# Reordering of the start-up phase: constant columns, first modulation row, first-chunk normalisation and transposes, and their PSUM banks

A Trainium2 kernel in raw Bass, reviewed for correctness before it was run.

## The reference

~~~python
import jax, jax.numpy as jnp
from jax import lax
import numpy as np
D_MODEL = 1024
BATCH = 1
SEQ = 256
DEPTH = 1
DEC_BATCH = 1
DEC_SEQ = 2048
PAST_LEN = 256
GRID_W = 64
N_HEADS_A = 8
HEAD_DIM = 64
W_A = N_HEADS_A * HEAD_DIM
W_B = 512
CONV_K = 31
CONV_PAD = CONV_K // 2
WIN_R_MAX = 8
WIN_C = 16
EPS = 1e-6
PROJ_SPLITS = (W_A, 2 * W_A, 3 * W_A, 4 * W_A, 4 * W_A + 2 * W_B, 4 * W_A + 3 * W_B)
D_IN = 4 * W_A + 3 * W_B + 2 * D_MODEL
kernel_name = "gated_natten_conformer_prefix_diffusion"
def rmsnorm(x, g):
    xf = x.astype(jnp.float32)
    y = xf * lax.rsqrt(jnp.mean(xf * xf, axis=-1, keepdims=True) + EPS)
    return (y * g.astype(jnp.float32)).astype(x.dtype)
def layernorm(x, g, b):
    xf = x.astype(jnp.float32)
    mu = jnp.mean(xf, axis=-1, keepdims=True)
    var = jnp.mean(jnp.square(xf - mu), axis=-1, keepdims=True)
    y = (xf - mu) * lax.rsqrt(var + EPS)
    return (y * g.astype(jnp.float32) + b.astype(jnp.float32)).astype(x.dtype)
def context_attention(q, k, v):
    s = jnp.einsum('bqhd,bkhd->bhqk', q, k).astype(jnp.float32) * (HEAD_DIM ** -0.5)
    p = jax.nn.softmax(s, axis=-1).astype(v.dtype)
    o = jnp.einsum('bhqk,bkhd->bqhd', p, v)
    return o.reshape(q.shape[0], q.shape[1], W_A)
def neighbourhood_attention(q, k, v, ck, cv, table):
    B, L, H, Dh = q.shape
    rows = L // GRID_W
    wr = min(WIN_R_MAX, rows)
    r = jnp.arange(rows)
    r0 = jnp.clip(r - wr // 2, 0, rows - wr)
    band = r0[:, None] + jnp.arange(wr)[None, :]
    cq = jnp.arange(GRID_W)
    c0 = jnp.clip(cq - WIN_C // 2, 0, GRID_W - WIN_C)
    col_ok = (cq[None, :] >= c0[:, None]) & (cq[None, :] < c0[:, None] + WIN_C)
    dr = band - r[:, None] + (WIN_R_MAX - 1)
    dc = jnp.clip(cq[None, :] - cq[:, None] + (WIN_C - 1), 0, 2 * WIN_C - 2)
    bias = table[:, dr[:, None, :, None], dc[None, :, None, :]]
    qg = q.reshape(B, rows, GRID_W, H, Dh)
    kb = k.reshape(B, rows, GRID_W, H, Dh)[:, band]
    vb = v.reshape(B, rows, GRID_W, H, Dh)[:, band]
    scale = Dh ** -0.5
    s_win = jnp.einsum('brchd,brkwhd->bhrckw', qg, kb).astype(jnp.float32) * scale
    s_win = s_win + bias.astype(jnp.float32)[None]
    s_win = jnp.where(col_ok[:, None, :], s_win, -jnp.inf)
    s_win = s_win.reshape(B, H, rows, GRID_W, wr * GRID_W)
    s_ctx = jnp.einsum('brchd,bshd->bhrcs', qg, ck).astype(jnp.float32) * scale
    p = jax.nn.softmax(jnp.concatenate([s_win, s_ctx], axis=-1), axis=-1).astype(v.dtype)
    p_win = p[..., :wr * GRID_W].reshape(B, H, rows, GRID_W, wr, GRID_W)
    p_ctx = p[..., wr * GRID_W:]
    o = jnp.einsum('bhrckw,brkwhd->brchd', p_win, vb) + jnp.einsum('bhrcs,bshd->brchd', p_ctx, cv)
    return o.reshape(B, L, H * Dh)
def conv_branch(glu, dw_w, dw_b, ln_g, ln_b):
    a, b = jnp.split(glu, 2, axis=-1)
    u = a * jax.nn.sigmoid(b)
    u = lax.conv_general_dilated(u, dw_w[:, None, :], window_strides=(1,),
                                 padding=[(CONV_PAD, CONV_PAD)],
                                 dimension_numbers=('NWC', 'WIO', 'NWC'),
                                 feature_group_count=W_B) + dw_b
    return jax.nn.silu(layernorm(u, ln_g, ln_b))
def mixer_layer(x, mod, rms_g, w_in, b_in, dw_w, dw_b, ln_g, ln_b, w_proj_a, w_proj_b, w_out, attend):
    shift, scale, gate = jnp.split(mod, 3, axis=-1)
    h = rmsnorm(x, rms_g) * (1 + scale) + shift
    q, k, v, z_a, glu, z_b, gates = jnp.split(h @ w_in + b_in, PROJ_SPLITS, axis=-1)
    B, L, _ = x.shape
    q = q.reshape(B, L, N_HEADS_A, HEAD_DIM)
    k = k.reshape(B, L, N_HEADS_A, HEAD_DIM)
    v = v.reshape(B, L, N_HEADS_A, HEAD_DIM)
    y_a = attend(q, k, v) * jax.nn.silu(z_a)
    y_b = conv_branch(glu, dw_w, dw_b, ln_g, ln_b) * jax.nn.silu(z_b)
    g_a, g_b = jnp.split(jax.nn.sigmoid(gates), 2, axis=-1)
    m = g_a * (y_a @ w_proj_a) + g_b * (y_b @ w_proj_b)
    return x + gate * (m @ w_out), k, v
def setup_inputs(seed: int = 0) -> dict:
    key = jax.random.key(seed)
    ks = jax.random.split(key, 20)
    n = jax.random.normal
    f32 = jnp.float32
    return {
        "x_prompt": n(ks[0], (BATCH, SEQ, D_MODEL), f32),
        "x_sample": n(ks[1], (DEC_BATCH, DEC_SEQ, D_MODEL), f32),
        "cache_k": n(ks[2], (DEC_BATCH, DEPTH, PAST_LEN, N_HEADS_A, HEAD_DIM), f32),
        "cache_v": n(ks[3], (DEC_BATCH, DEPTH, PAST_LEN, N_HEADS_A, HEAD_DIM), f32),
        "c": n(ks[4], (DEC_BATCH, D_MODEL), f32),
        "c_ctx": n(ks[5], (D_MODEL,), f32),
        "rms_g": 1.0 + 0.1 * n(ks[6], (DEPTH, D_MODEL), f32),
        "w_ada": 0.5 * D_MODEL ** -0.5 * n(ks[7], (DEPTH, D_MODEL, 3 * D_MODEL), f32),
        "b_ada": 0.01 * n(ks[8], (DEPTH, 3 * D_MODEL), f32),
        "w_in": D_MODEL ** -0.5 * n(ks[9], (DEPTH, D_MODEL, D_IN), f32),
        "b_in": 0.01 * n(ks[10], (DEPTH, D_IN), f32),
        "rel_bias": 0.1 * n(ks[11], (DEPTH, N_HEADS_A, 2 * WIN_R_MAX - 1, 2 * WIN_C - 1), f32),
        "dw_w": CONV_K ** -0.5 * n(ks[12], (DEPTH, CONV_K, W_B), f32),
        "dw_b": 0.01 * n(ks[13], (DEPTH, W_B), f32),
        "ln_g": 1.0 + 0.1 * n(ks[14], (DEPTH, W_B), f32),
        "ln_b": 0.01 * n(ks[15], (DEPTH, W_B), f32),
        "w_proj_a": W_A ** -0.5 * n(ks[16], (DEPTH, W_A, D_MODEL), f32),
        "w_proj_b": W_B ** -0.5 * n(ks[17], (DEPTH, W_B, D_MODEL), f32),
        "w_out": D_MODEL ** -0.5 * n(ks[18], (DEPTH, D_MODEL, D_MODEL), f32),
        "final_g": 1.0 + 0.1 * n(ks[19], (D_MODEL,), f32),
    }
def reference(x_prompt, x_sample, cache_k, cache_v, c, c_ctx, rms_g, w_ada, b_ada, w_in, b_in,
              rel_bias, dw_w, dw_b, ln_g, ln_b, w_proj_a, w_proj_b, w_out, final_g):
    x = x_prompt
    ks, vs = [], []
    for l in range(DEPTH):
        mod_ctx = jax.nn.silu(c_ctx) @ w_ada[l] + b_ada[l]
        x, k, v = mixer_layer(x, mod_ctx, rms_g[l], w_in[l], b_in[l], dw_w[l], dw_b[l], ln_g[l], ln_b[l],
                              w_proj_a[l], w_proj_b[l], w_out[l], context_attention)
        ks.append(k)
        vs.append(v)
    y_prompt = rmsnorm(x, final_g)
    state_k = jnp.stack(ks, axis=1)
    state_v = jnp.stack(vs, axis=1)
    z = x_sample
    for l in range(DEPTH):
        mod_lat = (jax.nn.silu(c) @ w_ada[l] + b_ada[l])[:, None, :]
        attend = lambda q, k, v, l=l: neighbourhood_attention(q, k, v, cache_k[:, l], cache_v[:, l], rel_bias[l])
        z, _, _ = mixer_layer(z, mod_lat, rms_g[l], w_in[l], b_in[l], dw_w[l], dw_b[l], ln_g[l], ln_b[l],
                              w_proj_a[l], w_proj_b[l], w_out[l], attend)
    y_sample = rmsnorm(z, final_g)
    return (y_prompt, y_sample, state_k, state_v)
_drawn_inputs = setup_inputs
def setup_inputs(seed=0):
    import zlib
    import numpy as np
    out = dict(_drawn_inputs(seed))
    spreads = {}
    factors = {'cache_k': 8.0,
     'cache_v': 7.398,
     'b_ada': 4.474,
     'b_in': 6.309,
     'rel_bias': 64.0,
     'dw_b': 8.0,
     'ln_g': 7.644,
     'ln_b': 64.0}
    for name, (base, spread) in spreads.items():
        noise = np.random.default_rng([zlib.crc32(name.encode()), seed]).standard_normal(out[name].shape)
        drawn = base * np.exp(spread * noise) if base else spread * noise
        out[name] = __import__('jax').numpy.asarray(drawn.astype(out[name].dtype))
    for name, factor in factors.items():
        out[name] = (out[name] * factor).astype(out[name].dtype)
    return out
~~~

## The kernel before

This version passed the check below.

Parts that the change does not touch are left out, as marked.

~~~python
from contextlib import ExitStack
import numpy as np
import concourse.bass as bass
from concourse import mybir
F32 = mybir.dt.float32
F32R = mybir.dt.float32r
BF16 = mybir.dt.bfloat16
ALU = mybir.AluOpType
ACT = mybir.ActivationFunctionType
AX_X = mybir.AxisListType.X
ds = bass.ds
P = 128
D = 1024
KC = D // P
LAT, CTX = 2048, 256
TOK = LAT + CTX
HEADS, DH = 8, 64
WA = WB = 512
TAPS, PAD = 31, 15
GRID, ROWS = 64, 32
WIN_R, WIN_C = 8, 16
EPS = 1e-6
# ... lines 23 to 27 left out
D_IN = G0 + 2 * D
R_BIN, R_DWB, R_LNG, R_LNB, R_RMS, R_BADA, R_C = 0, 44, 48, 52, 56, 64, 88
R_END = R_C + 2 * KC
CHUNKS = [(0, 512), (512, 512), (1024, 512), (1536, 512), (LAT, CTX)]
H = KC // 2
STEPS = [(c, k) for c in (0, 1, 4, 2, 3) for k in range(KC)]
STEP_AT = {s: i for i, s in enumerate(STEPS)}
TURNED_BY = [11, 12, 13, 14, 15, 16, 16, 16, 16]
GROUP_A = GROUP_B = None
HT_W = 8
RMS = [(0, 0, 2), (0, 2, 2), (1, 0, 2), (1, 2, 2), (4, 0, 2), (2, 0, 2), (2, 2, 2), (3, 0, 2), (3, 2, 2)]
RMS_AT = {(c, first): j for j, (c, first, _) in enumerate(RMS)}
OP_AT = {"A11": 0, "A12": 1, "S2": 2, "S1": 3, "S3": 4, "S4": 5, "A22": 6}
W_AT = {"B11": 0, "B21": 1, "T2": 2, "T1": 3, "T3": 4, "T4": 5, "B22": 6}
FACTORS = {"P1": ("A11", "B11"), "P2": ("A12", "B21"), "P6": ("S2", "T2"), "Q5": ("S1", "T1"), "P7": ("S3", "T3"),
           "P4": ("A22", "T4"), "Q3": ("S4", "B22")}
W_GROUPS = [(0, 2), (2, 4), (4, 6), (6, 7)]
GROUP_OF = {"P1": 1, "P2": 1, "P6": 2, "Q5": 2, "P7": 3, "P4": 3, "Q3": 4}
PART = {"C11": (0, 0), "C12": (1, 0), "C21": (0, 1), "C22": (1, 1)}
# ... lines 47 to 58 left out
FIRST, SECOND = pair_list()
PAIRS = FIRST + SECOND
NQ1, NQ = len(FIRST), len(PAIRS)
LAST_A, LAST_B = NQ - 2, NQ - 1
GLU_AT = [q for q, (kind, _, _) in enumerate(PAIRS) if kind == "glu"]
UNITS = [(0, 0), (1, 0), (2, 0), (0, 1), (1, 1), (2, 1), (3, 1), (3, 0)]
U1W, U2W = 2 * PAD + 1024 - PAD, 2 * PAD + 1024 + PAD + CTX + PAD
C1W, C2W = U1W - 2 * PAD, U2W - 2 * PAD
U_CTX = 2 * PAD + 1024 + PAD
# ... lines 68 to 101 left out
BLOCKS, CUNITS = context_list()
NB = len(BLOCKS)
CU_AT = {u: i for i, u in enumerate(CUNITS)}
ORDER = product_order()
CU0 = len(UNITS) + 7 * NQ1
MM_AT = {p: len(UNITS) + i + 1 + (len(CUNITS) if p[1] >= NQ1 else 0) for i, p in enumerate(ORDER)}
BLOCK_UNIT = [CU_AT[kind, n] for n, (kind, _) in enumerate(BLOCKS)]
CU_BANK = [(0, 2, 1, 3)[i % 4] for i in range(len(CUNITS))]
SLOT_OF_BLOCK = [(0, 5, 6, 1, 2, 3, 4)[n % 7] for n in range(36)] + [5, 6, 1, 2, 0, 4, 3, 5]
SLOT_BEFORE = [max([m for m in range(n) if SLOT_OF_BLOCK[m] == s], default=None) for n, s in enumerate(SLOT_OF_BLOCK)]
LOAD_AFTER = {n: [m for m in range(NB) if SLOT_BEFORE[m] == n] for n in range(NB)}
LAST_USE = {s: max(n for n in range(NB) if SLOT_OF_BLOCK[n] == s) for s in range(7)}
HALF_SLOTS = [0, 1, 6, 7, 4, 5, 2, 3, 8, 9]
# ... lines 115 to 145 left out
ACT_AT, SUM_AT = ({u: i + 1 for i, u in enumerate(seq)} for seq in copy_order())
def low_on_pool(q):
    return q >= 2 and q != NQ1 and PAIRS[q][0] != "q"
LOW_AT, DVE_LOWS, POOL_LOWS = {}, [0], [0]
# ... lines 150 to 208 left out
ROLES = {"q": ("hi", "lo"), "k": ("full", "hi", "lo"), "sk": ("out",), "ck": ("hi", "lo"), "v": ("full",), "sv": ("out",),
# ... lines 210 to 235 left out
def modulation(nc, io, cst, hT_hi, hT_lo):
    pl = front_plan()
    cx = context_plan([pl.at_context[s] for s in (5, 6, 7)])
    io.gate = nc.dram_tensor("gate_rows_dram", (2, D), F32, kind="Internal").ap()
    io.q_rows = nc.dram_tensor("q_rows", (HEADS, 2, DH, TOK), F32, kind="Internal").ap()
    io.k_hi, io.k_lo = (nc.dram_tensor(f"k_{h}_rows", (WA, KW), F32, kind="Internal").ap() for h in ("hi", "lo"))
    io.z_rows = nc.dram_tensor("z_rows", (HEADS, 2, DH, TOK // 2), F32, kind="Internal").ap()
    io.u_ctx = nc.dram_tensor("glu_context", (WB, CTX), F32, kind="Internal").ap()
    io.mem = mem = nc.sbuf_base - 2 * KC * HT_W * 4 - 4 * D
    io.stack = ctx = ExitStack()
    sem = lambda n: ctx.enter_context(nc.semaphore(n))
    def put(name, shape, at, dtype=F32):
        return nc.alloc_sbuf_tensor_at(name, shape, dtype, offset=mem + at)
    OP, HB = 16384, 8192
    WB_AT = [7 * OP, 7 * OP + 28672]
    RAW_AT = WB_AT[1] + 28672
    OUT_AT = RAW_AT + 8192
    HI_AT = OUT_AT + 5 * 2048
    ACC_AT = HI_AT + 3 * 2048
    U_AT = ACC_AT + 5248
    SQ_AT = U_AT + 5376
    SMALL_AT = SQ_AT + 2048
# ... lines 258 to 294 left out
    scale1, bias1 = put("scale1", [P, KC, 2], OUT_AT + 1024), put("scale_bias1", [P, KC], OUT_AT + 1024 + 64)
    taps = put("tap_rows", [P, P], OUT_AT + 1536)
    ada_row = put("ada_row", [P, 2, 512], OUT_AT + 2048)
    silu_wide, fold = put("silu_wide", [P, KC, 32], OUT_AT + 6144), put("fold_rows", [P, 2], OUT_AT + 7168)
    table_pad = put("table_pad", [HEADS, BT], U_AT)
    wada = [put(f"w_ada{i}", [P, 2, KC, 256], OP * o) for i, o in enumerate((4, 5, 6, 4))]
    wgate = put("w_gate", [P, KC, 256], HI_AT)
    gacc, grow = put("gate_acc", [P, 2, 256], HI_AT + 8192), put("gate_row", [1, 2, 256], HI_AT + 10240)
    gbias = put("gate_bias", [1, D], HI_AT + 12288)
    io.banks = banks = ctx.enter_context(nc.psum_tensor("banks", [P, 8, 512], F32))
    Z = banks[:, 4]
    ps_acc = banks[:, 5:8].rearrange("p a n -> p (a n)")
    ps_rows, ps_taps, ps_c = banks[:, 5, 0:R_C], banks[:, 6, 0:4 * TAPS], banks[:, 7, 0:2 * KC]
    ps_sum = [banks[:, 3], banks[:, 4]]
    ps_ada = [a.rearrange("p (h m g) -> p h m g", m=2, g=2) for a in (banks[:, 3, 0:8], banks[:, 4, 0:8])]
    ps_gate = banks[:, 7]
    start_in, rows_in = sem("start_in"), sem("rows_in")
    x_sem = {(c, f): sem(f"x_in{c}_{f}") for c, f in ((0, 0), (0, 2), (1, 0), (1, 2), (4, 0))}
    dve_set, tab_move = sem("constants_set"), sem("bias_table_moved")
    ada_in, gate_in, gb_in = [sem(f"weights_in{i}") for i in range(8)], sem("gate_in"), sem("gate_bias_in")
    cols_done, ada_out, ada_mm, ada_sum = sem("columns_done"), sem("rows_out"), sem("ada_turned"), sem("ada_sum")
    sq_done, rms_done, xn_done = sem("sq_done"), sem("rms_done"), sem("xn_done")
    tr_done, hf_done, hi_done, lo_done = sem("tr_done"), sem("hf_done"), sem("h_hi_done"), sem("h_lo_done")
    s_sum, s_hid, s_lod = sem("s_sums"), sem("s_hi_done"), sem("s_lo_done")
    w_in, w_t, w_hid, w_lod, w_low = sem("w_in"), sem("w_sums"), sem("w_hi_done"), sem("w_lo_done"), sem("w_lo_pool")
# ... lines 320 to 328 left out
    F_W, F_ONE, F_TR = 4, len(UNITS), 3
# ... lines 330 to 349 left out
    def slot_ap(q, part):
        return stg[:, c_slot(q, part)]
    def x_tile(c, t):
        if c == 0:
            return x_first[:, t]
# ... lines 355 to 360 left out
        return hf[(2 if c % 2 == 0 else 4) + k // H][:, k % H]
    def h_pair(c, k):
        if c == 4:
            return hc_hi[:, k], hc_lo[:, k]
        if c % 2 == 0:
            return a_hi[k // H][:, k % H], a_lo[k // H][:, k % H]
        if k >= H:
            return a_hi[6][:, k - H], a_lo[6][:, k - H]
        return a21_hi[:, k], a21_lo[:, k]
    def turn_place(s):
        c, k = STEPS[s]
        if c < 2:
            return banks[:, 5 + s % 3]
        if c == 4:
            return banks[:, 7, CTX * (k % 2):CTX * (k % 2) + CTX]
        return banks[:, 4 + 3 * (s % 2)]
    def turn_before(s):
        if s < 16:
            return s - 3 if s >= 3 else None
        if s < 24:
            return s - 1 if s >= 18 and s % 2 == 0 else None
        return s - 2 if s >= 26 else None
    def wait_c_free(eng, q, part):
        if q == LAST_B and part in ("C21", "C22"):
            wait_hi_read(eng, pl.last_hi[c_slot(q, part)])
            return
        back = 2 if part == "C12" else 1
        s = c_slot(q, part)
        if q < back:
            eng.wait_ge(out_d[s], pl.unit_total[s])
            return
# ... lines 392 to 485 left out
    def load_block(sp, n):
# ... lines 487 to 491 left out
        elif s == 3:
            sp.wait_ge(tr_done, F_TR + 24)
        elif s < 5:
            sp.wait_ge(mm, MM_AT[{1: "Q5", 2: "P7", 4: "Q3"}[s], NQ1 - 1])
# ... lines 496 to 508 left out
    def store_part(sp, q, part):
# ... lines 510 to 517 left out
        if kind == "z" or kind == "g":
# ... lines 519 to 522 left out
            if kind == "z" and col < ZA0 + WA:
                head = (col - ZA0) // DH
                for i in range(2):
                    sp.dma_start(io.z_rows[head + i, c % 2, :, 512 * (c // 2):512 * (c // 2) + 512],
                                 stg[DH * i:DH * i + DH, s]).then_inc(out_d[s], 16)
            else:
                sp.dma_start(io.proj[col:col + P, tok], stg[:, s]).then_inc(out_d[s], 16)
# ... lines 530 to 536 left out
        for i, (done, count, slot) in enumerate(((outs, pl.out_at[q, part], h), (lk, pl.hk_at[q, part], s))):
            sp.wait_ge(done, count)
            if kind == "q":
                head = (col - Q0) // DH
                for j in range(2):
                    sp.dma_start(io.q_rows[head + j, i, :, tok], stg_r[DH * j:DH * j + DH, slot].bitcast(F32)).then_inc(out_d[slot], 16)
            else:
                dst = (io.k_hi, io.k_lo)[i]
# ... lines 545 to 556 left out
    def load_u_ctx(sp, j):
        b = j - 4
        if b:
            sp.wait_ge(tap_done, TAPS * j)
        else:
            sp.wait_ge(u_pad, 2)
# ... lines 563 to 566 left out
    def store_unit(sp, i):
# ... lines 568 to 573 left out
        if kind in ("q", "k", "ck"):
            for j, r in enumerate(("hi", "lo")):
                h = half[r]
                if kind == "q":
                    head = (col - Q0) // DH
                    for e in range(2):
                        sp.dma_start(io.q_rows[head + e, j, :, LAT:TOK], xo_r[DH * e:DH * e + DH, h].bitcast(F32)).then_inc(xo_d[h], 16)
                else:
                    at = LAT if kind == "k" else TOK
# ... lines 583 to 586 left out
        if kind == "sk":
            sp.dma_start(io.state_k[:, col - K0:col - K0 + P].rearrange("(t p) d -> p t d", p=P), tiles).then_inc(xo_d[h], 16)
        elif kind == "sv":
            for dst in (io.v[LAT:TOK, col - V0:col - V0 + P], io.state_v[:, col - V0:col - V0 + P]):
                sp.dma_start(dst.rearrange("(t p) d -> p t d", p=P), tiles).then_inc(xo_d[h], 16)
        elif kind == "val":
            sp.dma_start(io.u_ctx[col - GA0:col - GA0 + P], xo[:, h]).then_inc(xo_d[h], 16)
# ... lines 594 to 601 left out
    def front_sync(sp, load_first):
        def load_ada(i):
            if i == 3:
                sp.wait_ge(ada_sum, 1)
            for h in range(2):
                col = h * D + 256 * i
# ... lines 608 to 618 left out
                sp.wait_ge(mm, len(UNITS))
                sp.wait_ge(tab_move, 16 + 16 * QC)
                sp.dma_start(gbias[:], io.b_ada[2 * D:3 * D].unsqueeze(0)).then_inc(gb_in, 16)
            col = 2 * D + 256 * g
            sp.dma_start(wgate[:], io.w_ada[:, col:col + 256].rearrange("(c p) n -> p c n", p=P)).then_inc(gate_in, 16)
        def store_gate(g):
            sp.wait_ge(grow_done, g + 1)
            sp.dma_start(io.gate[:, 256 * g:256 * g + 256].unsqueeze(0), grow[:]).then_inc(grow_out, 16)
        for r, a in ((0, io.c_ctx), (KC, io.c)):
            sp.dma_start(c_rows[r:r + KC, :], a.rearrange("(r p) -> r p", p=P)).then_inc(start_in, 16)
        sp.dma_start(cst.ident[:], io.ident).then_inc(start_in, 16)
        load_x(sp, 0, 0)
        load_x(sp, 0, 2)
        load_ada(0)
        load_first_w(0)
        load_ada(1)
        load_first_w(1)
        load_ada(2)
        load_first_w(2)
        load_ada(3)
        load_x(sp, 1, 0)
        load_x(sp, 1, 2)
        sp.wait_ge(dve_set, 2)
        pad3 = table_pad[:].rearrange("h (r c) -> h r c", c=BW_C)
        sp.dma_start(pad3[:, 4:19, 8:39], io.rel_bias).then_inc(tab_move, 16)
        load_first_w(3)
# ... lines 645 to 763 left out
    def front_pool(pool):
        pool.memset(half[:], -0.5).then_inc(rms_done, 1)
        pool.wait_ge(rms_done, 1)
        def inverse_root(j):
            c, first, w = RMS[j]
            t = slice(4 * c + first, 4 * c + first + w)
            pool.wait_ge(sq_done, 2 * j + 2)
            if j:
                pool.wait_ge(rms_done, 2 * j + 1)
            pool.tensor_scalar(tmp[:, 0:w], ssum[:, t], 1.0 / D, EPS, ALU.mult, ALU.add).then_inc(rms_done, 1)
            pool.wait_ge(rms_done, 2 * j + 2)
            pool.tensor_tensor(rstd[:, t], tmp[:, 0:w], half[:, 0:w], ALU.pow).then_inc(rms_done, 1)
        def key_low(q, part):
            if (q, part) not in pl.hk_at:
# ... lines 778 to 848 left out
    S_AT = {s: n + 1 for n, s in enumerate(("S1", "S2", "S3", "S4"))}
    def front_act(act, first_exponents):
# ... lines 851 to 853 left out
        act.dma_start(taps[0:4 * TAPS, :], io.dw_w.rearrange("k (b p) -> (k b) p", p=P)).then_inc(rows_in, 16)
        act.wait_ge(tr_done, 1)
        act.activation(silu_c[:], ps_c, ACT.Silu).then_inc(ada_out, 1)
        act.wait_ge(dve_set, 1)
        act.activation(silu_wide[:, :, 0:2], ps_c.rearrange("p (g k) -> p k g", g=2), ACT.Silu).then_inc(ada_out, 1)
        sq = [0]
        def row_of(i):
            act.wait_ge(ada_sum, i + 1)
            if i >= 2:
                act.wait_ge(ada_mm, i - 1)
            act.activation(ada_row[:, i % 2], ps_sum[i % 2], ACT.Copy).then_inc(ada_out, 1)
        def squares(c, t):
            if t % 2 == 0:
                act.wait_ge(*x_in[c, t])
            if sq[0]:
                act.wait_ge(sq_done, sq[0])
            act.activation(square[:], x_tile(c, t), ACT.Square, accum_out=ssum[:, 4 * c + t:4 * c + t + 1]).then_inc(sq_done, 1)
            sq[0] += 1
        def first_high(n):
            act.wait_ge(bw_in[n % 2], 16 * (n // 2 + 1))
            act.activation(fw_hi[n][:], fw_raw[n % 2][:], ACT.Copy).then_inc(bw_hid, 1)
        def modulate(s):
            c, k = STEPS[s]
            w, g = CHUNKS[c][1], 0 if c == 4 else 1
            if s < KC and s % 2 == 0:
                act.wait_ge(cols_done, 4 + 3 * (s // 2) + 3)
            act.wait_ge(tr_done, F_TR + s + (2 if c == 4 and s % 2 == 0 else 1))
            act.activation(h_f32(c, k), turn_place(s)[:, 0:w], ACT.Identity,
                           bias=cst.shift[:, k, g:g + 1], scale=cst.scale[:, k, g:g + 1]).then_inc(hf_done, 1)
        def evict_unit(u):
            n, c = UNITS[u]
# ... lines 885 to 888 left out
        def high(q, group):
# ... lines 890 to 896 left out
            if q == 0:
                act.wait_ge(tr_done, F_TR + KC)
            elif q == 1:
                act.wait_ge(mm, 6)
# ... lines 901 to 910 left out
            else:
                src = t_raw[b][:, a:e]
            act.activation(w_hi[b][:, a:e], src, ACT.Copy, scale=scale).then_inc(w_hid, 1)
        def s_high(g, i, half_of=None):
            op = (2, 3, 4, 5)[i]
# ... lines 916 to 918 left out
            part = slice(0, H) if half_of is None else slice(2 * half_of, 2 * half_of + 2)
            act.activation(a_hi[op][:, part], s_raw[op][:, part], ACT.Copy).then_inc(s_hid, 2 if half_of is None else 1)
        def first_part(q):
            kind, cols = cols_of(q)
# ... lines 923 to 925 left out
        def second_part(q):
            kind, cols = cols_of(q)
            wait_c_free(act, q, "C12")
            act.wait_ge(mm, MM_AT["P6", q])
            act.activation(part_ap(q, "C12"), result_ap(q, banks[:, q % 2]), ACT.Identity, bias=bias_of(kind, cols[1]), scale=-1.0).then_inc(copied, 1)
        def third_part(q):
            kind, cols = cols_of(q)
            wait_c_free(act, q, "C22")
            act.wait_ge(mm, MM_AT["P7", q])
            act.activation(part_ap(q, "C22"), result_ap(q, banks[:, q % 2]), ACT.Identity, bias=bias_of(kind, cols[1]), scale=-1.0).then_inc(copied, 1)
        def fourth_part(q):
            kind, cols = cols_of(q)
# ... lines 938 to 942 left out
        def key_high(q, part):
            wait_hi_free(act, q, part)
            wait_summed(act, q, part)
            act.activation(stg_r[:, pl.hi_slot[q, part]], slot_ap(q, part), ACT.Copy).then_inc(outs, 1)
        def finish_part(q, part):
            kind, cols = cols_of(q)
# ... lines 949 to 960 left out
        def value_copy(q, part):
# ... lines 962 to 964 left out
            act.wait_ge(vt, pl.vt_at[q, part])
            act.activation(stg[:, pl.hi_slot[q, part]], Z, ACT.Copy).then_inc(outs, 1)
        def conv_copy(j):
            w = C1W if j < 4 else C2W
            act.wait_ge(tap_done, TAPS * (j + 1))
            if j:
                act.wait_ge(conv_d, conv_out(j))
            else:
                act.wait_ge(gmm_done, 4)
            act.activation(acc_sb[:, 0:w], ps_acc[:, 0:w], ACT.Copy).then_inc(conv_c, 1)
        def block_high(n):
            s = SLOT_OF_BLOCK[n]
            act.wait_ge(bw_in[s], 16 * cw_count[n] + (32 if s < 2 else 0))
            act.activation(cw_hi[s][:], cw_raw[s][:], ACT.Copy, scale=scale_of(BLOCKS[n][0])).then_inc(bw_hid, 1)
        def evict_context(i):
            kind, n = CUNITS[i]
# ... lines 981 to 988 left out
                act.activation(xo[:, cx.half[i, "full"]], src, ACT.Identity, bias=bias_of(kind, col)).then_inc(one_out, 1)
            wait_half_free(act, i, role)
            dst = (xo_r if role == "hi" else xo)[:, cx.half[i, role]]
            if kind in ("sk", "ck", "sv"):
                op = act.activation(dst, src, ACT.Copy)
            else:
                op = act.activation(dst, src, func_of(kind), bias=bias_of(kind, col))
            op.then_inc(one_out, 1)
        squares(0, 0)
        squares(0, 1)
        squares(0, 2)
        squares(0, 3)
        row_of(0)
        first_high(0)
        modulate(0)
        modulate(1)
        row_of(1)
        first_high(1)
        modulate(2)
        modulate(3)
        first_high(2)
        row_of(2)
        modulate(4)
        modulate(5)
        row_of(3)
        squares(1, 0)
        squares(1, 1)
# ... lines 1016 to 1134 left out
        finish_part(b, "C22")
        finish_part(a, "C12")
        first_exponents()
        finish_part(b, "C12")
        fourth_part(a)
        fourth_part(b)
    def front_dve(dve, first_softens):
        dve.memset(silu_wide[:], 0.0).then_inc(dve_set, 1)
        dve.memset(table_pad[:], 0.0).then_inc(dve_set, 1)
        dve.memset(ones[:], 1.0).then_inc(dve_set, 1)
        dve.wait_ge(start_in, 48)
        dve.tensor_reduce(fold[:], cst.ident[:].rearrange("p (g c) -> p c g", g=4)[:, 0:2], AX_X, ALU.add).then_inc(dve_set, 1)
        dve.wait_ge(tr_done, 2)
        dve.tensor_copy(cst.cols[:, 0:R_C], ps_rows).then_inc(cols_done, 1)
        dve.wait_ge(tr_done, 3)
        dve.tensor_copy(cst.taps[:], ps_taps).then_inc(cols_done, 1)
        dve.wait_ge(cols_done, 2)
        dve.tensor_scalar(cst.qbias[:], cst.cols[:, 0:4], -DH ** -0.5, None, ALU.mult).then_inc(cols_done, 1)
        dve.tensor_scalar(bias1[:], cst.cols[:, R_BADA + KC:R_BADA + 2 * KC], 1.0, None, ALU.add).then_inc(cols_done, 1)
        def normalize(j, tiles=(0, 1)):
            c, first, n = RMS[j]
            dve.wait_ge(rms_done, 2 * j + 3)
            for t in tiles:
                x = x_tile(c, first + t)
                dve.tensor_scalar(x, x, rstd[:, 4 * c + first + t:4 * c + first + t + 1], None, ALU.mult).then_inc(xn_done, 1)
        def first_low(n):
            dve.wait_ge(bw_hid, n + 1)
            dve.tensor_tensor(fw_lo[n][:], fw_raw[n % 2][:], fw_hi[n][:].bitcast(F32), ALU.subtract).then_inc(bw_lod, 1)
        def coefficients(i):
            dve.wait_ge(ada_mm, i + 1)
            if i == 0:
                dve.wait_ge(cols_done, 4)
            k = slice(2 * i, 2 * i + 2)
            wide = lambda a: a.unsqueeze(2).to_broadcast([P, 2, 2])
            dve.tensor_tensor(scale1[:, k], ps_ada[i % 2][:, 1], wide(bias1[:, k]), ALU.add
                              ).then_inc(cols_done, 1)
            dve.tensor_tensor(cst.shift[:, k], ps_ada[i % 2][:, 0],
                              wide(cst.cols[:, R_BADA + 2 * i:R_BADA + 2 * i + 2]), ALU.add).then_inc(cols_done, 1)
            dve.wait_ge(cols_done, 4 + 3 * i + 1)
            dve.tensor_tensor(cst.scale[:, k], scale1[:, k], wide(cst.cols[:, R_RMS + 2 * i:R_RMS + 2 * i + 2]),
                              ALU.mult).then_inc(cols_done, 1)
        def split_high(s):
            c, k = STEPS[s]
# ... lines 1178 to 1187 left out
        def low(q, group):
# ... lines 1189 to 1191 left out
            if group in (0, 3):
                if q == 0:
                    dve.wait_ge(bw_lod, 4)
                    dve.wait_ge(tr_done, F_TR + KC)
                elif q >= 2 and q not in (NQ1, NQ1 + 1):
                    dve.wait_ge(mm, MM_AT[("P2", "", "", "Q3")[group], q - 2])
# ... lines 1198 to 1208 left out
        def operand_sum(g, name, part_of=None):
            part = slice(0, H) if part_of is None else slice(2 * part_of, 2 * part_of + 2)
            if name == "S1":
                dve.wait_ge(hf_done, 16 if g == 0 else 38 + 2 * part_of)
                dve.wait_ge(tr_done, F_TR + (16 if g == 0 else 40 if part_of else 38))
                op = dve.tensor_tensor(s_raw[3][:, part], hf[4][:, part], hf[5][:, part], ALU.subtract)
            elif name == "S2":
# ... lines 1216 to 1233 left out
        def sum_11(q):
            dve.wait_ge(mm, MM_AT["P2", q])
            dve.wait_ge(copied, ACT_AT["s1", q])
            dve.tensor_tensor(part_ap(q, "C11"), result_ap(q, Z), part_ap(q, "C11"), ALU.add).then_inc(summed, 1)
        def sum_12(q):
            dve.wait_ge(mm, MM_AT["Q3", q])
            dve.wait_ge(copied, ACT_AT["s2", q])
            dve.tensor_tensor(part_ap(q, "C12"), result_ap(q, banks[:, 2 + q % 2]), part_ap(q, "C12"), ALU.add).then_inc(summed, 1)
        def sum_22(q):
            dve.wait_ge(mm, MM_AT["Q5", q])
            dve.wait_ge(copied, ACT_AT["s3", q])
            dve.tensor_tensor(part_ap(q, "C22"), result_ap(q, banks[:, 2 + q % 2]), part_ap(q, "C22"), ALU.add).then_inc(summed, 1)
        def glu_second(q):
            j = GLU_AT.index(q)
# ... lines 1248 to 1251 left out
            if j:
                dve.wait_ge(tap_done, TAPS * j)
            dve.tensor_tensor(u_buf[:, at:at + 512], slot_ap(q, "C22"), slot_ap(q, "C21"), ALU.mult).then_inc(u_done, 1)
            b = j % 4
            if j < 4:
# ... lines 1257 to 1260 left out
        def glu_first(q):
# ... lines 1262 to 1264 left out
            dve.wait_ge(outs, pl.out_at[q, "C11"])
            dve.tensor_tensor(u_buf[:, at:at + 512], slot_ap(q, "C12"), glu_gate[:], ALU.mult).then_inc(u_done, 1)
        def tap(j, k):
            w, b = C1W if j < 4 else C2W, j % 4
# ... lines 1269 to 1277 left out
            else:
                dve.wait_ge(tap_done, TAPS * j + k)
                op = dve.scalar_tensor_tensor(dst, src, by, dst, ALU.mult, ALU.add)
            op.then_inc(tap_done, 1)
# ... lines 1282 to 1297 left out
        def gate_bias(g):
# ... lines 1299 to 1302 left out
            dve.tensor_tensor(grow[:], ps_gate[0:1].rearrange("p (e n) -> p e n", e=2),
                              gbias[:, 256 * g:256 * g + 256].unsqueeze(1).to_broadcast([1, 2, 256]), ALU.add).then_inc(grow_done, 1)
        def block_low(n):
            s, scale = SLOT_OF_BLOCK[n], scale_of(BLOCKS[n][0])
# ... lines 1307 to 1309 left out
        def evict_context(i):
# ... lines 1311 to 1315 left out
            if kind == "val":
# ... lines 1317 to 1319 left out
                dve.scalar_tensor_tensor(xo[:, cx.half[i, "out"]], src, bias_of(kind, col),
                                         xo[:, cx.half[CU_AT["gate", n - 1], "sig"]], ALU.add, ALU.mult).then_inc(one_dve, 1)
                return
            wait_half_free(dve, i, "lo")
            dve.wait_ge(one_out, cx.on_act[i])
            hi, lo = xo_r[:, cx.half[i, "hi"]].bitcast(F32), xo_r[:, cx.half[i, "lo"]]
            if kind == "ck":
                op = dve.tensor_tensor(lo, src, hi, ALU.subtract)
            else:
                op = dve.scalar_tensor_tensor(lo, src, bias_of(kind, col), hi, ALU.add, ALU.subtract)
            op.then_inc(one_dve, 1)
        normalize(0)
        normalize(1)
        coefficients(0)
        first_low(0)
        split(0)
        split(1)
        first_low(1)
        coefficients(1)
        split(2)
        split(3)
        first_low(2)
        coefficients(2)
        split(4)
        split(5)
        coefficients(3)
        split(6)
        normalize(2)
        split(7)
        normalize(3)
        first_low(3)
# ... lines 1351 to 1462 left out
    def front_pe(pe, first_scores):
        pe.wait_ge(start_in, 48)
        pe.transpose(ps_c, c_rows[:], cst.ident[0:2 * KC, 0:2 * KC]).then_inc(tr_done, 1)
        pe.wait_ge(ada_out, 2)
        pe.wait_ge(dve_set, 4)
        def ada_products(i):
            pe.wait_ge(ada_in[i], 32)
            if i >= 2:
                pe.wait_ge(cols_done, 4 + 3 * (i - 1))
            for r in range(KC // 4):
                for g in range(4):
                    last = pe.matmul(ps_sum[i % 2][32 * g:32 * g + 32], silu_wide[:, 4 * r + g], wada[i][:, :, 4 * r + g],
                                     start=(r == 0), stop=(r == KC // 4 - 1))
            last.then_inc(ada_sum, 1)
        def turn_row(i):
            pe.wait_ge(ada_out, 2 + i + 1)
            for h in range(2):
                for m in range(2):
                    at = 256 * h + P * m
                    last = pe.matmul(ps_ada[i % 2][:, h, m], ada_row[:, i % 2, at:at + P], fold[:], start=True, stop=True)
            last.then_inc(ada_mm, 1)
        tiles_before = {0: 4, 1: 8, 4: 10, 2: 14, 3: 18}
        def turn(s):
            c, k = STEPS[s]
            if k == 0:
                pe.wait_ge(xn_done, tiles_before[c])
            if turn_before(s) is not None:
                pe.wait_ge(hf_done, turn_before(s) + 1)
            elif s == 16:
                pe.wait_ge(grow_done, 4)
                pe.wait_ge(hf_done, 16)
            elif s == 24:
                pe.wait_ge(summed, SUM_AT["c11", NQ1 - 1])
                pe.wait_ge(hf_done, 24)
            for t in range(CHUNKS[c][1] // P):
                tr = pe.transpose(turn_place(s)[:, P * t:P * t + P], x_tile(c, t)[:, P * k:P * k + P], cst.ident[:])
            tr.then_inc(tr_done, 1)
        def unit_products(u, k):
            n, c = UNITS[u]
# ... lines 1502 to 1504 left out
            pe.matmul(out, fw_hi[n][:, k], lo, start=False, stop=False)
            op = pe.matmul(out, fw_lo[n][:, k], hi, start=False, stop=(k == KC - 1))
            if k == KC - 1:
                op.then_inc(mm, 1)
        def step(i, which):
            pe.wait_ge(lo_done, i + 1)
            for u in which:
                if i < KC:
                    pe.wait_ge(bw_lod, UNITS[u][0] + 1)
                elif i == KC and u >= 4:
                    pe.wait_ge(one_out, u - 3)
                unit_products(u, i % KC)
        pe.wait_ge(rows_in, 16 * 7)
        pe.transpose(ps_rows, rows[0:R_C, :], cst.ident[0:R_C, 0:R_C]).then_inc(tr_done, 1)
        pe.transpose(ps_taps, taps[0:4 * TAPS, :], cst.ident[0:4 * TAPS, 0:4 * TAPS]).then_inc(tr_done, 1)
        pe.wait_ge(cols_done, 2)
        for s in range(3):
            turn(s)
        ada_products(0)
        turn_row(0)
        ada_products(1)
        step(0, [0])
        step(1, [0])
        turn_row(1)
        turn(3)
        turn(4)
        step(0, [1])
        step(1, [1])
        step(2, [0, 1])
        turn(5)
        step(3, [0, 1])
        turn(6)
        ada_products(2)
        step(0, [2])
        step(1, [2])
        turn_row(2)
        step(2, [2])
        step(3, [2])
        ada_products(3)
        turn(7)
        step(4, [0, 1, 2])
        turn_row(3)
# ... lines 1547 to 1620 left out
        def turn_values(q, part):
# ... lines 1622 to 1631 left out
            for t in range(4):
                tr = pe.transpose(Z[:, P * t:P * t + P], stg[:, c_slot(q, part), P * t:P * t + P], cst.ident[:])
            tr.then_inc(vt, 1)
        def gate_matmul(g):
            pe.wait_ge(gchain, 16 * g + 16)
# ... lines 1637 to 1752 left out
QR, QC = 8, 16
BANDS = [(0, 12, 0), (4, 16, 1), (12, 16, 1), (20, 12, 2)]
SETS = [(0, 24, 0), (8, 32, 1), (24, 32, 1), (40, 24, 2)]
ROW_TYPES = [(4, 12), (0, 16), (0, 12)]
COL_TYPES = [(8, 24), (0, 32), (0, 24)]
BW_R, BW_C = 16, 47
BT = 24 * BW_C
ST = (QR - 1) * BW_C + BW_R * BW_C
MASKED = 1e30
LT = 16
TPH = LT + CTX // P
NG = 3
NT = HEADS * TPH
KW = TOK + CTX
# ... lines 1767 to 1771 left out
T_W = _o
# ... lines 1773 to 1786 left out
def attend(nc, io, cst):
    ctx = io.stack
    sem = lambda n: ctx.enter_context(nc.semaphore(n))
# ... lines 1790 to 1836 left out
    PAIRS = [(8 * e + b, 8 * e + 4 + b) for e in range(2) for b in range(4)] + [(LT, LT + 1)]
    PPH = len(PAIRS)
    TILES = [i for pair in PAIRS for i in pair]
    BODY = [(m // TPH, TILES[m % TPH]) for m in range(NT)]
# ... lines 1841 to 1861 left out
    TURN_BANK, TURNED_BEFORE, LN_AFTER = {}, {}, {}
# ... lines 1863 to 1878 left out
    Y_PARTS = [([0], 4), ([1], 8), ([2], 9)]
# ... lines 1880 to 2233 left out
MC = [(0, 256), (256, 512), (768, 512), (1280, 512), (1792, 512)]
NTOK = TOK // P
TILE_CHUNK = [0, 0] + [c for c in range(1, 5) for _ in range(4)]
RING = [4, 5, 0, 1, 2, 3]
OUT_BANKS = [6, 7, 4, 5, 0, 1, 2, 3]
OUT_TILES = list(range(14, NTOK)) + list(range(14))
PLAIN = 4
OUT_UNITS = [(0, 0), (0, 1), (1, 0), (1, 1), (2, 0), (2, 1), (3, 1), (3, 0)]
NU, NE = len(OUT_UNITS), (NTOK - PLAIN) // 2
BLOCK_PRODUCTS = [("P1", "A11", "B11"), ("P5", "S1", "T1"), ("P6", "S2", "T2"), ("P2", "A12", "B21"), ("P7", "S3", "T3"),
                  ("P3", "S4", "B22"), ("P4", "A22", "T4")]
OM_AT = {(n, e): NU + 7 * e + i + 1 for e in range(NE) for i, (n, _, _) in enumerate(BLOCK_PRODUCTS)}
PARTS = {"C11": (0, 0, "P2"), "C22": (1, 1, "P7"), "C12": (0, 1, "P3"), "C21": (1, 0, "P4")}
Z_AT = {(part, e): NU + 4 * e + i + 1 for e in range(NE) for i, part in enumerate(PARTS)}
SLOT_TILE = {"A11": 0, "S1": 0, "S2": 1, "A12": 1, "S3": 2, "S4": 2, "A22": 3}
SUMS = {"S1": ("A21", "A22"), "S2": ("S1", "A11"), "S3": ("A11", "A21"), "S4": ("A12", "S2")}
T_SUMS = {"T1": ("B12", "B11"), "T3": ("B22", "B12"), "T2": ("B22", "T1"), "T4": ("B21", "T2")}
T_HIGHS, T_LOWS = ["T1", "T3", "T2", "T4"], ["T1", "T3", "T2", "T4"]
POOL_SUMS = [("T2", 0), ("T4", 0)] + [(s, e) for e in range(NE) for s in ("S1", "S2", "S3", "S4")]
POOL_SUM_AT = {s: i + 1 for i, s in enumerate(POOL_SUMS)}
HIGHS = ["A11", "S1", "S2", "A12", "S3", "S4", "A22"]
LOWS = ["A11", "S1", "A12", "S2", "S3", "S4", "A22"]
HIGH_AT = {(s, e): 7 * e + i + 1 for e in range(NE) for i, s in enumerate(HIGHS)}
LOW_OF = {(s, e): 7 * e + i + 1 for e in range(NE) for i, s in enumerate(LOWS)}
M_UNITS = [(0, o, b) for e in ((0, 1, 2), (3, 4), (5, 6), (7,)) for b in range(2) for o in e]
M_UNITS += [(c, o, b) for c in range(1, 5) for o in range(8) for b in range(2)]
M_AT = {u: n for n, u in enumerate(M_UNITS)}
XR = 5
MR = 4
LN_AT = [TPH * 2 + 10, TPH * 2 + 16] + [TPH * n + 15 for n in range(3, 7)]
EARLY = 6
BLOCK_SEM = {"B11": 0, "B12": 1, "B22": 2, "B21": 3}
class Tail:
    pass
def tail(nc, io, cst):
    T = Tail()
    ctx = io.stack
    sem = lambda n: ctx.enter_context(nc.semaphore(n))
# ... lines 2272 to 2282 left out
    Y_AT = ln_at + 18432
    X_AT = Y_AT + 32768
# ... lines 2285 to 2726 left out
    WP_AT = [4, 6, 7, 9, 10, 12, 15]
    WO_AT = [1, 2, 3, 4, 6, 8, 10, 12]
    YA_AT = [(8, 10), (8, 11)]
# ... lines 2730 to 3109 left out
IN_NAMES = ["x_prompt", "x_sample", "cache_k", "cache_v", "c", "c_ctx", "rms_g", "w_ada", "b_ada", "w_in", "b_in",
            "rel_bias", "dw_w", "dw_b", "ln_g", "ln_b", "w_proj_a", "w_proj_b", "w_out", "final_g"]
OUTS = [("y_prompt", (CTX, D)), ("y_sample", (LAT, D)), ("state_k", (CTX, WA)), ("state_v", (CTX, WA))]
class Arrays:
    pass
def build(nc, io):
    io.proj = nc.dram_tensor("proj", (D_IN, TOK), F32, kind="Internal").ap()
    io.v = nc.dram_tensor("v_tokens", (TOK, WA), F32, kind="Internal").ap()
    io.conv = nc.dram_tensor("conv", (WB, TOK), F32, kind="Internal").ap()
    io.ya = nc.dram_tensor("ya", (WA, TOK), F32, kind="Internal").ap()
    io.m = nc.dram_tensor("merged", (D, TOK), F32, kind="Internal").ap()
    io.table = nc.dram_tensor("shifted_bias", (HEADS, QC, ST), F32, kind="Internal").ap()
    cst = Arrays()
    with ExitStack() as ctx:
        sb = lambda n, s, d=F32: ctx.enter_context(nc.sbuf_tensor(n, s, d))
# ... lines 3125 to 3130 left out
        with ExitStack() as c2:
            hT_hi = c2.enter_context(nc.sbuf_tensor("hT_hi", [P, KC, HT_W], F32R))
            hT_lo = c2.enter_context(nc.sbuf_tensor("hT_lo", [P, KC, HT_W], F32R))
            modulation(nc, io, cst, hT_hi, hT_lo)
            with nc.sbuf_tensor("xn_b", [P, 8, D], F32) as xn:
# ... lines 3136 to 3140 left out
def kernel(**inputs):
# ... lines 3142 to 3154 left out
    for name, a in given.items():
        a = np.ascontiguousarray(a).reshape(flat.get(name, np.shape(a)))
        arrays[f"in_{name}"] = a
        aps[name] = nc.dram_tensor(f"in_{name}", a.shape, mybir.dt.from_np(a.dtype), kind="ExternalInput").ap()
    for name, shape in OUTS:
        aps[name] = nc.dram_tensor(f"out_{name}", shape, F32, kind="ExternalOutput").ap()
# ... lines 3161 to 3167 left out
~~~

## The change

The change shortens the time before the first projection products. Tiles 0 and 1 of the first chunk are transposed as soon as they are normalised. The constant rows and taps move to banks that are still idle, and the fourth turn gets a bank of its own. The vector engine evicts the first modulation row, the scalar engine normalises tile 3, and dummy transposes keep the tensor engine busy while it waits.

~~~diff
--- before.py
+++ after.py
@@ -303,9 +303,9 @@
     gbias = put("gate_bias", [1, D], HI_AT + 12288)
     io.banks = banks = ctx.enter_context(nc.psum_tensor("banks", [P, 8, 512], F32))
     Z = banks[:, 4]
     ps_acc = banks[:, 5:8].rearrange("p a n -> p (a n)")
-    ps_rows, ps_taps, ps_c = banks[:, 5, 0:R_C], banks[:, 6, 0:4 * TAPS], banks[:, 7, 0:2 * KC]
+    ps_rows, ps_taps, ps_c = banks[:, 0, 0:R_C], banks[:, 1, 0:4 * TAPS], banks[:, 7, 0:2 * KC]
     ps_sum = [banks[:, 3], banks[:, 4]]
     ps_ada = [a.rearrange("p (h m g) -> p h m g", m=2, g=2) for a in (banks[:, 3, 0:8], banks[:, 4, 0:8])]
     ps_gate = banks[:, 7]
     start_in, rows_in = sem("start_in"), sem("rows_in")
@@ -369,15 +369,15 @@
         return a21_hi[:, k], a21_lo[:, k]
     def turn_place(s):
         c, k = STEPS[s]
         if c < 2:
-            return banks[:, 5 + s % 3]
+            return banks[:, 2 if s == 3 else 5 + (s if s < 3 else s - 4) % 3]
         if c == 4:
             return banks[:, 7, CTX * (k % 2):CTX * (k % 2) + CTX]
         return banks[:, 4 + 3 * (s % 2)]
     def turn_before(s):
         if s < 16:
-            return s - 3 if s >= 3 else None
+            return None if s < 4 else s - 3 if s >= 7 else s - 4
         if s < 24:
             return s - 1 if s >= 18 and s % 2 == 0 else None
         return s - 2 if s >= 26 else None
     def wait_c_free(eng, q, part):
@@ -627,10 +627,10 @@
         for r, a in ((0, io.c_ctx), (KC, io.c)):
             sp.dma_start(c_rows[r:r + KC, :], a.rearrange("(r p) -> r p", p=P)).then_inc(start_in, 16)
         sp.dma_start(cst.ident[:], io.ident).then_inc(start_in, 16)
         load_x(sp, 0, 0)
+        load_ada(0)
         load_x(sp, 0, 2)
-        load_ada(0)
         load_first_w(0)
         load_ada(1)
         load_first_w(1)
         load_ada(2)
@@ -997,10 +997,12 @@
         squares(0, 0)
         squares(0, 1)
         squares(0, 2)
         squares(0, 3)
-        row_of(0)
         first_high(0)
+        act.wait_ge(xn_done, 2)
+        act.wait_ge(rms_done, 5)
+        act.activation(x_first[:, 3], x_first[:, 3], ACT.Copy, scale=rstd[:, 3:4]).then_inc(xn_done, 1)
         modulate(0)
         modulate(1)
         row_of(1)
         first_high(1)
@@ -1143,15 +1145,19 @@
         dve.memset(table_pad[:], 0.0).then_inc(dve_set, 1)
         dve.memset(ones[:], 1.0).then_inc(dve_set, 1)
         dve.wait_ge(start_in, 48)
         dve.tensor_reduce(fold[:], cst.ident[:].rearrange("p (g c) -> p c g", g=4)[:, 0:2], AX_X, ALU.add).then_inc(dve_set, 1)
-        dve.wait_ge(tr_done, 2)
-        dve.tensor_copy(cst.cols[:, 0:R_C], ps_rows).then_inc(cols_done, 1)
-        dve.wait_ge(tr_done, 3)
-        dve.tensor_copy(cst.taps[:], ps_taps).then_inc(cols_done, 1)
-        dve.wait_ge(cols_done, 2)
-        dve.tensor_scalar(cst.qbias[:], cst.cols[:, 0:4], -DH ** -0.5, None, ALU.mult).then_inc(cols_done, 1)
-        dve.tensor_scalar(bias1[:], cst.cols[:, R_BADA + KC:R_BADA + 2 * KC], 1.0, None, ALU.add).then_inc(cols_done, 1)
+        def columns():
+            dve.wait_ge(tr_done, 2)
+            dve.tensor_copy(cst.cols[:, 0:R_C], ps_rows).then_inc(cols_done, 1)
+            dve.wait_ge(tr_done, 3)
+            dve.tensor_copy(cst.taps[:], ps_taps).then_inc(cols_done, 1)
+            dve.wait_ge(cols_done, 2)
+            dve.tensor_scalar(cst.qbias[:], cst.cols[:, 0:4], -DH ** -0.5, None, ALU.mult).then_inc(cols_done, 1)
+            dve.tensor_scalar(bias1[:], cst.cols[:, R_BADA + KC:R_BADA + 2 * KC], 1.0, None, ALU.add).then_inc(cols_done, 1)
+        def first_row():
+            dve.wait_ge(ada_sum, 1)
+            dve.tensor_copy(ada_row[:, 0], ps_sum[0]).then_inc(ada_out, 1)
         def normalize(j, tiles=(0, 1)):
             c, first, n = RMS[j]
             dve.wait_ge(rms_done, 2 * j + 3)
             for t in tiles:
@@ -1328,15 +1334,17 @@
             else:
                 op = dve.scalar_tensor_tensor(lo, src, bias_of(kind, col), hi, ALU.add, ALU.subtract)
             op.then_inc(one_dve, 1)
         normalize(0)
-        normalize(1)
+        columns()
+        first_row()
         coefficients(0)
+        normalize(1, (0,))
         first_low(0)
         split(0)
         split(1)
+        coefficients(1)
         first_low(1)
-        coefficients(1)
         split(2)
         split(3)
         first_low(2)
         coefficients(2)
@@ -1480,9 +1488,14 @@
                 for m in range(2):
                     at = 256 * h + P * m
                     last = pe.matmul(ps_ada[i % 2][:, h, m], ada_row[:, i % 2, at:at + P], fold[:], start=True, stop=True)
             last.then_inc(ada_mm, 1)
-        tiles_before = {0: 4, 1: 8, 4: 10, 2: 14, 3: 18}
+        tiles_before = {1: 8, 4: 10, 2: 14, 3: 18}
+        def first_turn(s, tiles):
+            pe.wait_ge(xn_done, tiles[-1] + 1)
+            for t in tiles:
+                tr = pe.transpose(turn_place(s)[:, P * t:P * t + P], x_tile(0, t)[:, P * s:P * s + P], cst.ident[:])
+            return tr
         def turn(s):
             c, k = STEPS[s]
             if k == 0:
                 pe.wait_ge(xn_done, tiles_before[c])
@@ -1513,26 +1526,32 @@
                     pe.wait_ge(bw_lod, UNITS[u][0] + 1)
                 elif i == KC and u >= 4:
                     pe.wait_ge(one_out, u - 3)
                 unit_products(u, i % KC)
+        def keep_busy(n):
+            for _ in range(n):
+                pe.transpose(banks[:, 4, 0:P], cst.ident[:], cst.ident[:])
+        keep_busy(20)
+        for s in range(4):
+            first_turn(s, (0, 1))
         pe.wait_ge(rows_in, 16 * 7)
         pe.transpose(ps_rows, rows[0:R_C, :], cst.ident[0:R_C, 0:R_C]).then_inc(tr_done, 1)
         pe.transpose(ps_taps, taps[0:4 * TAPS, :], cst.ident[0:4 * TAPS, 0:4 * TAPS]).then_inc(tr_done, 1)
-        pe.wait_ge(cols_done, 2)
-        for s in range(3):
-            turn(s)
         ada_products(0)
         turn_row(0)
+        keep_busy(8)
+        for s in range(4):
+            first_turn(s, (2, 3)).then_inc(tr_done, 1)
+        turn(4)
+        pe.wait_ge(cols_done, 2)
+        step(0, [0])
         ada_products(1)
-        step(0, [0])
         step(1, [0])
         turn_row(1)
-        turn(3)
-        turn(4)
+        turn(5)
         step(0, [1])
         step(1, [1])
         step(2, [0, 1])
-        turn(5)
         step(3, [0, 1])
         turn(6)
         ada_products(2)
         step(0, [2])
~~~

## The check

The check is the build for the chip, then a run in the instruction-level simulator with its race detector on. The run must end, and the outputs must be finite and agree with the reference within bounds. The ways it can end:

A. it passes
B. a data race: two accesses to the same memory (SBUF, PSUM or DRAM) that nothing orders, a PSUM bank conflict among them
C. a semaphore race: a wait that different increments can meet, or an increment or clear that is not ordered with a wait and can change what the wait sees
D. deadlock or hang: instructions wait on each other for ever, whether the build finds the cycle, the simulator stops, or the run times out
E. NaN or inf turns up in an output or on the way
F. wrong values: finite, but they differ from the reference by more than the check allows
G. a read of memory that was never written or still holds another tile's data, or an access out of bounds
H. the build refuses the kernel: no space, an operand or instruction that the hardware rules do not allow, or a check of the builder such as low-precision accumulation
I. the chip stops the program with an error

## The review, before the run

**PSUM banks, in order of risk.**

Bank 7: `ps_c` is read by the two Silu activations. PE waits `ada_out` 2 before `first_turn(2, ...)` writes there. Safe.

Banks 0 and 1: `ps_rows` and `ps_taps` now sit where the first units are expected to accumulate. DVE reads them in `columns()`. PE has `pe.wait_ge(cols_done, 2)` before `step(0, [0])`, the first product. Safe.

Bank 2: turn 3 lives here until `modulate(3)` reads it. The unit-to-bank line is not shown. `one_out, u - 3` for u >= 4 suggests u % 4, so unit 2 owns bank 2. `step(0, [2])` comes after `step(3, [0, 1])`, which waits `lo_done` 4. The split of step 3 follows `hf_done` 4, so the bank has been read by then.

Banks 5 to 7: turns 4, 5, 6 reuse the banks of 0, 1, 2 and wait `hf_done` 1, 2, 3. From turn 7 the distance is three: 7 goes to bank 5 after 4, 8 to bank 6 after 5, 15 to bank 7 after 12. `turn_before` matches throughout.

The last turn in bank 7 is now 15 instead of 14, and `ps_gate` is bank 7. The gate weights load only after `sp.wait_ge(mm, len(UNITS))`. Eight finished units need `lo_done` 16, hence `hf_done` 16. Turn 16 also waits `hf_done` 16.

Banks 3 and 4: `first_row` reads bank 3 after `ada_sum` 1, and `turn_row(0)` overwrites it after `ada_out` 3. `keep_busy` writes bank 4 only before `ada_products(1)`, on the same engine, with no reader between.

**Semaphore counts.**

`tr_done`: 1 to 3 for c, rows and taps. The first `first_turn` loop increments nothing. The second gives 4 to 7, and turn 4 gives 8. `F_TR + s + 1` still holds.

`ada_out`: ACT 1 and 2, DVE 3, then `row_of(1)` 4. PE's wait for 2 precedes `ada_sum` 1. `row_of(1)` needs `ada_sum` 2, which PE issues after `turn_row(0)`. The two engines are ordered.

`xn_done`: DVE gives 1 and 2. Then DVE (tile 2) and ACT (tile 3) give 3 and 4 in either order. ACT waits for 2 first, so it cannot satisfy the earlier wait. The visible waits are 2, 4, 8 and up; 4 needs both increments. No visible wait asks for 3. This pair of unordered increments deserves the least trust, if the detector dislikes two sources.

`cols_done`: 4 after `columns`, 7 after `coefficients(0)`, 10 after `coefficients(1)`. `modulate(0)` needs 7 and `modulate(2)` needs 10. Good.

**Deadlock trace.** `normalize(0)` feeds the half turns. PE then does rows, taps and `ada_products(0)`. DVE does `columns`, `first_row`, `coefficients(0)` and tile 2; ACT does tile 3 independently. The second half turns run, `modulate(0)` gives `hf_done` 1, and turn 4 and `split(0)` proceed. `step(0, [0])` has `bw_lod` 1. `ada_products(1)` lets `row_of(1)` follow `modulate(1)`, then `turn_row(1)`, `coefficients(1)` and `first_low(1)`. `step(0, [1])` comes after these. No cycle.

**SBUF.** ACT's in-place scaling of `x_first[:, 3]` waits `rms_done` 5, which Pool reaches after `sq_done` 4, so the load and `squares(0, 3)` are behind it. `rstd[:, 3:4]` is the right column. `row_of(2)` rewrites `ada_row[:, 0]` after `ada_mm` 1.

`first_high(0)` no longer follows `ada_sum` 1. That matters if `fw_hi[0]` overlaps the constant rows. Those seem to lie in the OUT area and the weights elsewhere; the placement lines are not shown.

The `load_ada(0)` and `load_x(0, 2)` swap involves no visible wait and separate semaphores.

**Reads and numerics.** Both halves of each turn, columns 0:256 and 256:512, are written before `modulate`. Copy with a per-partition scale is the same fp32 multiply; the Trainium skill's "ScalarE: Activation LUTs" page allows a pointer scale.

Chances: A 85, B 5, C 4, D 2, E 0.5, F 1, G 0.5, H 1.5, I 0.5.

Forecast: A

## The result

The version passed the check. It also gave the right result on a Trainium2 chip.

## An earlier try

An earlier version of this change failed with a semaphore race:

~~~text
SemaphoreRace: Activation (I-17584) increments semaphore 125:xn_done from 2 to 3 and is not ordered after PE (I-2015)'s wait for it >= 2, which can be met by DVE (I-13267) (incremented it to 1), DVE (I-13268) (incremented it to 2) and also by DVE (I-13267) (incremented it to 1) and this update: on hardware the wait may pass after either.
~~~

From that version to this one:

~~~diff
--- before.py
+++ after.py
@@ -993,18 +993,19 @@
                 op = act.activation(dst, src, ACT.Copy)
             else:
                 op = act.activation(dst, src, func_of(kind), bias=bias_of(kind, col))
             op.then_inc(one_out, 1)
         squares(0, 0)
         squares(0, 1)
         squares(0, 2)
         squares(0, 3)
         first_high(0)
+        act.wait_ge(xn_done, 2)
         act.wait_ge(rms_done, 5)
         act.activation(x_first[:, 3], x_first[:, 3], ACT.Copy, scale=rstd[:, 3:4]).then_inc(xn_done, 1)
         modulate(0)
         modulate(1)
         row_of(1)
         first_high(1)
         modulate(2)
         modulate(3)
         first_high(2)
~~~

## Why

The riskiest place is `xn_done`, which now has two incrementing engines. DVE's `normalize(0)` adds 1 and 2 for tiles 0 and 1. `normalize(1, (0,))` adds one for tile 2, and the scalar engine adds one for tile 3. PE waits for 2 in `first_turn(s, (0, 1))` and for 4 in `first_turn(s, (2, 3))`.

The earlier try decides what matters here. The diff between the two versions is one line, `act.wait_ge(xn_done, 2)`. Without it, ACT waited only for `rms_done` 5. That count comes from Pool and says nothing about DVE having finished tile 1. The count of 2 could then be DVE's first increment plus ACT's, and PE could transpose tile 1 before it was normalised. The tool named exactly that pair. With the line, ACT adds only after DVE's two increments, so the wait for 2 has one meaning.

The increments to 3 and 4 may still come in either order. No printed wait asks for 3, and 4 needs both. The next DVE increments, from `normalize(2)`, cannot stand in for ACT's. `normalize(2)` follows `coefficients(1)`, which waits for `ada_mm` 2. PE raises that in `turn_row(1)`, after its wait for 4.

`ada_out` is shared the same way but is ordered throughout. ACT gives 1 and 2. `first_row` gives 3 after `ada_sum` 1, which PE issues after its own wait for 2. `row_of(1)` gives 4 after `ada_sum` 2, which PE issues after `turn_row(0)` has waited for 3. Had the new `first_row` lacked its `ada_sum` wait, it could also have read bank 3 too early.

`tr_done` keeps its numbering. The columns take 1 to 3, the first halves add nothing, and the second halves add 4 to 7. `modulate(s)` waits for `F_TR + s + 1`, which is 4 to 7 for those turns. An increment on the first halves would have let DVE's wait for 2 pass before the rows were transposed.

The banks fit the new order. Turns 0 to 2 now start before the rows and taps, so those had to leave banks 5 and 6, and they go to 0 and 1. Turn 2 overwrites `ps_c` in bank 7 only after PE's wait for `ada_out` 2. Turns 4, 5 and 6 follow 0, 1 and 2 in their banks, four back. For turns 7 to 15 the distance is three. A distance of four at turn 7 would have let it overwrite turn 4 in bank 5 unread.

A turn written in two halves keeps its first half. By the Trainium skill's "PSUM — Partial Sum Buffer", a clearing write drops status bits in the bank, not the other columns' data.

The start-up chain has no cycle. After its opening waits, on `start_in`, `ada_out` 2 and `dve_set` 4, PE needs only `normalize(0)` for the first halves. It then gives DVE the rows, the taps and `ada_sum` 1. DVE answers with `ada_out` 3, PE with `ada_mm` 1, and DVE with the coefficients and tile 2. ACT's tile 3 comes before `modulate(0)` in its stream and needs nothing from the coefficients.

The evidence does not settle everything. The lines that give each unit its bank and place `fw_hi` and the raw rows are left out, so only the pass covers them. No printed run removed any other wait. No time is printed, so whether the start-up became shorter is not shown.

## On a chip

This version also gave the right result on a Trainium2 chip. One right run does not visit every order of the two engines' increments; the tool's text on the earlier try says a hardware wait "may pass after either". Whether `keep_busy` helps is open: the Trainium skill's "TensorE: Matmul & The Clock Gate" says transposes do not count as busy to the clock gate as matmuls do.

## The review in hindsight

The forecast was right. The step that decided it was "ACT waits for 2 first, so it cannot satisfy the earlier wait." That is the very line whose absence failed the earlier try.

One small gap remained next to it. The review called the unordered pair 3 and 4 the least trusted place and said "4 needs both increments". It did not rule out that later DVE increments from `normalize(2)` could make up a 4 without ACT's. The code closes this: `coefficients(1)` waits for `ada_mm` 2, which PE gives after its wait for 4, and `normalize(2)` stands later in DVE's order.

For banks 0 and 1 the review relied on `pe.wait_ge(cols_done, 2)`. That is correct, though `turn(4)` already implies it: it waits for `hf_done` 1, and `modulate(0)` waits for `cols_done` 7.

## What to carry to other kernels

When work counted by one semaphore is split over two engines, list for every wait all sets of increments that can reach its value. An increment by the second engine must be unable to replace one of the first engine's, for example by a wait on the first engine's count before it adds. A wait on some other semaphore does not do this unless its count comes after the first engine's increments or after the wait in question; `rms_done` 5 came after neither. Check later increments too, not only the pair that was split.
